# A change to a kernel

A Trainium2 kernel in Tile. Each change is traced through the code before it is run; then its result is given, and at the end why.

## The inputs

From the reference program:

~~~python
D_MODEL = 1024
BATCH = 1
SEQ = 1024
DEPTH = 2
DEC_BATCH = 8
DEC_SEQ = 8
PAST_LEN = 8192
PAGE_SIZE = 128
GM_WIDTH = 1024
GM_GROUPS = 8
GM_GROUP_CH = GM_WIDTH // GM_GROUPS
CHUNK = 128
HEAD_DIM = 64
HEADS_PER_GROUP = 8
DIL_CONFIGS = ((128, 1), (512, 4), (2048, 16))
N_DIL = 3
ATT_QKV_WIDTH = N_DIL * HEADS_PER_GROUP * HEAD_DIM
ATT_OUT_WIDTH = HEADS_PER_GROUP * HEAD_DIM
BAND = 128
ROPE_THETA = 10000.0
RMS_EPS = 1e-6
LN_EPS = 1e-5
NEG = -1e30
kernel_name = 'dilated_gmlp_hybrid_step'
_drawn_inputs = setup_inputs
def setup_inputs(seed: int = 0) -> dict:
    key = jax.random.key(seed)
    ks = jax.random.split(key, 24)
    f32 = jnp.float32
    def nrm(k, shape, scale):
        return scale * jax.random.normal(k, shape, f32)
    in_width = sum(_proj_sizes())
    cshape = lambda win: (DEPTH, DEC_BATCH, min(win, PAST_LEN), 2, HEADS_PER_GROUP, HEAD_DIM)
    return {
        'x_prompt': nrm(ks[0], (BATCH, SEQ, D_MODEL), 1.0),
        'x_sample': nrm(ks[1], (DEC_BATCH, DEC_SEQ, D_MODEL), 1.0),
        'cache_kv_w128': nrm(ks[2], cshape(128), 1.0),
        'cache_kv_w512': nrm(ks[3], cshape(512), 1.0),
        'cache_kv_w2048': nrm(ks[4], cshape(2048), 1.0),
        'c_prompt': nrm(ks[5], (BATCH, D_MODEL), 1.0),
        'c_sample': nrm(ks[6], (DEC_BATCH, D_MODEL), 1.0),
        'w_ada': nrm(ks[7], (DEPTH, D_MODEL, 3 * D_MODEL), 0.5 * D_MODEL ** -0.5),
        'b_ada': nrm(ks[8], (DEPTH, 3 * D_MODEL), 0.01),
        'norm_g': 1.0 + nrm(ks[9], (DEPTH, D_MODEL), 0.05),
        'w_in': nrm(ks[10], (DEPTH, D_MODEL, in_width), D_MODEL ** -0.5),
        'gm_ln_g': 1.0 + nrm(ks[11], (DEPTH, GM_WIDTH), 0.05),
        'gm_ln_b': nrm(ks[12], (DEPTH, GM_WIDTH), 0.02),
        'gm_ws': nrm(ks[13], (DEPTH, GM_GROUPS, CHUNK, CHUNK), CHUNK ** -0.5),
        'gm_bs': 1.0 + nrm(ks[14], (DEPTH, GM_GROUPS, CHUNK), 0.1),
        'w_gm_out': nrm(ks[15], (DEPTH, GM_WIDTH, D_MODEL), GM_WIDTH ** -0.5),
        'w_att_out': nrm(ks[16], (DEPTH, ATT_OUT_WIDTH, D_MODEL), ATT_OUT_WIDTH ** -0.5),
        'w_o': nrm(ks[17], (DEPTH, D_MODEL, D_MODEL), D_MODEL ** -0.5),
        'final_g': 1.0 + nrm(ks[18], (D_MODEL,), 0.05),
    }
def setup_inputs(seed=0):
    import zlib
    import numpy as np
    out = dict(_drawn_inputs(seed))
    spreads = {}
    factors = {'cache_kv_w128': 6.912,
     'cache_kv_w512': 6.9,
     'cache_kv_w2048': 7.074,
     'b_ada': 3.82,
     'gm_ln_b': 2.91,
     'gm_bs': 4.803}
    for name, (base, spread) in spreads.items():
        noise = np.random.default_rng([zlib.crc32(name.encode()), seed]).standard_normal(out[name].shape)
        drawn = base * np.exp(spread * noise) if base else spread * noise
        out[name] = __import__('jax').numpy.asarray(drawn.astype(out[name].dtype))
    for name, factor in factors.items():
        out[name] = (out[name] * factor).astype(out[name].dtype)
    return out
~~~

## The kernel

This version passes the check below. Parts that the changes do not touch are left out, as marked.

~~~python
from collections import deque
from contextlib import ExitStack
import numpy as np
import concourse.bass as bass
import concourse.tile as tile
from concourse import mybir
from concourse._compat import with_exitstack
import concourse._compat as _compat
def _quiet(msg, *args, **kwargs):
    pass
_compat.warn_once_per_call_stack = _quiet
_compat.log.warn_once_per_call_stack = _quiet
try:
    bass.log.warn_once_per_call_stack = _quiet
except Exception:
    pass
FT = mybir.dt.float32
FR = mybir.dt.float32r
AF = mybir.ActivationFunctionType
OP = mybir.AluOpType
AX = mybir.AxisListType
D = 1024
SEQ = 1024
NB = 8
NT = 8
SMP = NB * NT
T = SEQ + SMP
L = 2
PAST = 8192
RMS_EPS = 1e-6
LN_EPS = 1e-5
NEG = -1e30
P0 = (0, 384, 768)
PW = (384, 384, 320)
NP = 3
NSLOT = 21
SLOT = 1152
NH = 8
WARM = 0
XS = 6
RATE = (3.2, 2.8)
SHUF = [(x + 16) % 32 for x in range(32)]
C0 = {"u": 0, "v": 1024, "za": 2048, "q": 3072, "k": 4608, "val": 6144, "zb": 7680, "ga": 8192, "gb": 9216}
CONST = {}
def _col_time():
    c = np.arange(SEQ)
    return 16 * (c % 64) + c // 64
def _group_time(g):
    if g == 2:
        return _col_time()
    x = np.arange(SEQ)
    if g == 1:
        blk, q = x // 128, x % 128
        r4, b, m, i = blk // 2, blk % 2, q // 32, q % 32
        return 16 * (32 * b + i) + r4 + 4 * m
    b, q = x // 128, x % 128
    return 128 * b + 16 * (q % 8) + q // 8
def _head_dim_order():
    p = np.arange(64)
    a, w = p // 32, p % 32
    return (w // 16) * 32 + a * 16 + w % 16
def _chunk_order():
    q = np.arange(128)
    return 16 * (q % 8) + q // 8
def _constants():
    half = 32
    inv = (10000.0 ** (-np.arange(half, dtype=np.float64) / half)).astype(np.float32)
    pos = np.concatenate([_col_time(), np.tile(PAST + np.arange(NT), NB)]).astype(np.float32)
    ang = (inv[:, None] * pos[None, :]).astype(np.float64)
    d = np.tile(_head_dim_order(), 2)
    cos = np.cos(ang)[d % 32].astype(np.float32)
    sin = (np.sin(ang)[d % 32] * np.where(d < 32, -1.0, 1.0)[:, None]).astype(np.float32)
    rope = np.concatenate([cos, sin], axis=1)
    def mask(ok):
        return np.where(ok, 0.0, NEG).astype(np.float32)
    parts = {}
# ... lines 77 to 114 left out
    at, off = {}, 0
    for k, v in parts.items():
        at[k] = (off, v.shape[1])
        off += v.shape[1]
    return rope, np.concatenate(list(parts.values()), axis=1), at
ROPE, PACK, PACK_AT = _constants()
NPACK = PACK.shape[1]
# ... lines 122 to 137 left out
JOBS = _job_list()
def _job_columns(job):
    kind = job[0]
    if kind in ("val", "q", "k"):
        _, g, pr = job
        base = C0[kind] + g * 512 + pr * 128
        if kind == "val":
            return base + np.arange(128)
        d = _head_dim_order()
        return base + np.concatenate([d, 64 + d])
    return C0[kind] + job[1] * 128 + np.arange(128)
class Builder:
    def __init__(self, ctx, tc, a):
# ... lines 151 to 153 left out
        pool = lambda name, bufs, **k: ctx.enter_context(tc.tile_pool(name=name, bufs=bufs, **k))
# ... lines 155 to 168 left out
    def nm(self, s):
        self.nname += 1
        return f"{s}{self.nname}"
    def slot(self, shape, dt=FT, name="s"):
        return self.spool.tile(shape, dt, name=self.nm(name), tag="slot")
    def half(self, shape=(128, 384), dt=FT, name="h"):
        return self.hpool.tile(list(shape), dt, name=self.nm(name), tag="half")
    def sm(self, shape, dt=FT, name="m", bufs=2):
        return self.small.tile(list(shape), dt, name=self.nm(name), tag=name, bufs=bufs)
    PB = {"pj": 3, "s": 2, "pt": 1, "o": 1, "mi": 1}
    def ps(self, tag):
        return self.psum.tile([128, 512], FT, name=self.nm("ps" + tag), tag=tag, bufs=self.PB[tag])
    def act(self, dt=FR):
        return self.apool.tile([128, 2, 8, 384], dt, name=self.nm("act"), tag="act")
    def triple(self, n, dt=FT, name="t3"):
        tiles = [self.slot([128, 3, 384], dt, name) for _ in range(-(-n // 3))]
        return [tiles[i // 3][:, i % 3, :] for i in range(n)]
    def pk(self, name):
        o, w = PACK_AT[name]
        return self.pack[:, o:o + w]
    def copy(self, out, in_):
        self.nc.scalar.activation(out, in_, AF.Copy)
    def split(self, hi, lo, src, eng=None):
        self.nc.scalar.activation(hi, src, AF.Copy)
        if eng == "both":
            m = src.shape[-1] // 2
            for e, c in ((self.nc.gpsimd, slice(m)), (self.nc.vector, slice(m, None))):
                e.tensor_tensor(lo[:, c], src[:, c], hi[:, c].bitcast(FT), op=OP.subtract)
        else:
            (eng or self.nc.vector).tensor_tensor(lo, src, hi.bitcast(FT), op=OP.subtract)
    def load(self, out, in_):
        self.nc.sync.dma_start(out, in_)
    def store(self, out, in_, delay=1):
        self.after(lambda: self.nc.sync.dma_start(out, in_), delay)
    def after(self, fn, delay=1):
        self.later.append([delay, fn])
    def run_later(self):
        keep, go = [], []
        for e in self.later:
            e[0] -= 1
            (go if e[0] <= 0 else keep).append(e)
        self.later = keep
        for e in go:
            e[1]()
    def flush_later(self):
        while self.later:
            self.run_later()
    def start_weights(self):
        a, seq = self.a, []
        for l in range(L):
            for j in range(len(JOBS)):
                seq.append(a["win"][l, j])
            for kind in ("B0", "A0", "B1", "O0", "A1", "B2", "O1", "A2", "O2"):
                if kind[0] == "B":
                    seq += [a["watt"][l, i] for i in range(4)]
                else:
                    w = a["wgm"] if kind[0] == "A" else a["wo"]
                    seq += [w[l, c] for c in range(8)]
        self.wseq, self.wraw, self.whl, self.wi = seq, {}, {}, 0
    def w_load(self, n):
        for i in range(self.wi, min(n, len(self.wseq))):
            if i not in self.wraw and i not in self.whl:
                t = self.slot([128, 1024], name="wraw")
                self.load(t, self.wseq[i])
                self.wraw[i] = t
    def w_split(self, i, eng=None):
        if i in self.wraw and i not in self.whl:
            hi = self.slot([128, 1024], FR, "whi")
            lo = self.slot([128, 1024], FR, "wlo")
            self.split(hi, lo, self.wraw.pop(i), eng or self.nc.gpsimd)
            self.whl[i] = (hi, lo)
    def w_get(self, eng=None):
        i = self.wi
        self.w_load(i + 1)
        self.w_split(i, eng)
        r = self.whl.pop(i)
        self.wi += 1
        return r
    def w_ahead(self, eng=None, n=1):
        for i in range(n):
            self.w_split(self.wi + i, eng)
        self.w_load(self.wi + n + 1)
    def half_stream(self, seq, depth=2, ahead=2, engs=(None,)):
        raws = {}
        def raw(i):
            if i < len(seq):
                n = seq[i].shape[-1]
                raws[i] = self.slot([128, n], name="craw")
                self.load(raws[i], seq[i])
        for i in range(ahead):
            raw(i)
        ready = deque()
        n = 0
        for i in range(len(seq)):
            t = raws.pop(i)
            for o in range(0, t.shape[-1], 512):
                hl = self.slot([128, 2, 512], FR, "chl")
                self.split(hl[:, 0], hl[:, 1], t[:, o:o + 512], engs[n % len(engs)])
                n += 1
                if o + 512 == t.shape[-1]:
                    raw(i + ahead)
                ready.append(hl)
                if len(ready) > depth:
                    hl = ready.popleft()
                    yield hl[:, 0], hl[:, 1]
        while ready:
            hl = ready.popleft()
            yield hl[:, 0], hl[:, 1]
    def scores2(self, l):
        nc, a = self.nc, self.a
        sc2 = self.slot([128, 1024], name="sc2")
        self.sc2 = sc2[:, 0:512].rearrange("p (a b) -> p a b", b=128)
        self.swork = sc2[:, 512:1024]
        tiles = {}
        def raw(i):
            if i < 64:
                t = tiles[i] = self.slot([128, 2, 512], name="kq")
                self.load(t[:, 0], a["kc2"][l, i // 8, i % 8])
                q = self.q2_d[l]
                self.load(t[:, 1], bass.AP(tensor=q.tensor, offset=q.offset + i * 512, ap=[[0, 128], [1, 512]]))
        def reduce(i):
            b, r = i // 8, i % 8
            o = self.sc2[:, b // 2, 64 * (b % 2) + 4 * r:64 * (b % 2) + 64]
            pst = list(o.ap[0])[0]
            o = bass.AP(tensor=o.tensor, offset=o.offset, ap=[[pst, 128], [32, 2], [1, 4]])
            nc.vector.tensor_reduce(o, tiles.pop(i)[:, 0].rearrange("p (q h d) -> p q h d", q=2, h=4), axis=AX.X, op=OP.add)
            self.g2_rows = (i + 1) // 8
        raw(0)
# ... lines 297 to 305 left out
    def bg_step(self):
        for q in (self.bgq, self.urgent):
            if q:
                if next(q[0], StopIteration) is StopIteration:
                    q.popleft()
                return True
        return False
    def attending(self):
        return self.att or any(self.pipe)
    def tick(self, n, rate):
        if n == 1:
            self.g2_advance()
        if n >= 1:
            if self.side and next(self.side[0], StopIteration) is StopIteration:
                self.side.popleft()
        if n == 0 and self.attending():
# ... lines 322 to 325 left out
            if self.att:
                self.att_parts(*self.att[0], "q")
        elif n == 1:
            if self.pipe[1]:
                self.att_b(*self.pipe[1])
            if self.att:
                self.att_parts(*self.att[0], "k")
        elif n == 2 and self.pipe[2]:
            self.att_c(*self.pipe[2])
        if self.attending() or self.side:
# ... lines 336 to 341 left out
    def drain(self, more):
        n = 0
        while more():
            self.run_later()
            for i in range(3):
                self.tick(i, 1)
            n += 1
            if n > 3000:
                raise RuntimeError("background work is missing")
        return n
    def hurry(self):
        while self.urgent:
            yield from self.urgent.popleft()
    def idle(self, n):
        yield from self.hurry()
        for _ in range(n):
            yield
    def g2_advance(self):
        if self.g2 is not None and next(self.g2, StopIteration) is StopIteration:
            self.g2 = None
    def busy(self):
        return self.attending() or self.side or self.bgq or self.urgent or self.later or self.g2
    def setup(self):
        nc, a = self.nc, self.a
        self.credit = 0
        ct = self.cpool.tile([128, 8, 9], FT, name="ct")
        self.load(ct, a["cT"])
        self.pack = self.cpool.tile([128, NPACK], FT, name="pack")
        self.mh = self.cpool.tile([128, 4], FT, name="mh")
        nc.vector.memset(self.mh, -0.5)
        self.lnm = self.cpool.tile([128, 4], FT, name="lnm")
        th = self.half(name="cth")[:, :72]
        nc.scalar.activation(th, ct.rearrange("p a b -> p (a b)"), AF.Tanh, scale=0.5)
        sc = self.half(name="csc")[:, :72].rearrange("p (a b) -> p a b", b=9)
        nc.vector.scalar_tensor_tensor(sc, th.rearrange("p (a b) -> p a b", b=9), 1.0, ct, op0=OP.add, op1=OP.mult)
        nc.vector.tensor_scalar(sc, sc, 0.5, None, op0=OP.mult)
        self.chl = self.cpool.tile([128, 8, 18], FR, name="chl")
        self.split(self.chl[:, :, 0:9], self.chl[:, :, 9:18], sc)
        self.ng = self.cpool.tile([128, 3 * L + 1, 8], FT, name="ng")
        self.bada = self.cpool.tile([128, L, 24], FT, name="bada")
        d = lambda shape, name: self.dram.tile(list(shape), FT, name=name, tag=name)
# ... lines 383 to 393 left out
    def late_consts(self):
        a = self.a
        self.load(self.pack, a["pack"])
        self.load(self.ng, a["ngT"])
        self.load(self.bada, a["badaT"])
    def ada(self, l, parts, *how):
        nc = self.nc
        if l not in self.mods:
            m = {}
            m["mod"] = self.cpool.tile([128, 24, 10], FT, name=f"mod{l}", tag=f"mod{l}")
            m["gs"] = self.cpool.tile([128, 8, 9], FT, name=f"gs{l}", tag=f"gs{l}")
            m["gate"] = self.cpool.tile([128, 8, 9], FT, name=f"gate{l}", tag=f"gate{l}")
            self.mods[l] = m
        m = self.mods[l]
        mod = m["mod"]
        st = self.half_stream([self.a["wada"][l, n, kk] for n in parts for kk in range(4)], *how)
        for n in parts:
            ps = self.ps("mi")
            for k in range(8):
                hi, lo = next(st)
                mm = [(18, hi), (9, lo)]
                for w, t in (mm[::-1] if k == 7 else mm):
                    nc.tensor.matmul(ps[0:w, :], self.chl[:, k, 0:w], t, start=(k == 0 and w == 18),
                                     stop=(k == 7 and w == 18))
                yield
            rows = self.slot([128, 512], name="arow")[0:18]
            self.copy(rows, ps[0:18, :])
            yield
            ps = self.ps("mi")
            for j in range(4):
                nc.tensor.matmul(ps[:, j * 10:j * 10 + 10], rows[:, j * 128:j * 128 + 128], self.pk("sela")[0:18, :],
                                 start=True, stop=True)
            nc.vector.tensor_tensor(mod[:, 4 * n:4 * n + 4, :], ps[:, 0:40].rearrange("p (a b) -> p a b", b=10),
                                    self.bada[:, l, 4 * n:4 * n + 4].unsqueeze(2).to_broadcast([128, 4, 10]), op=OP.add)
            if n in (2, 3):
                c = slice(4 * n - 8, 4 * n - 4)
                nc.vector.scalar_tensor_tensor(m["gs"][:, c], mod[:, 4 * n:4 * n + 4, 0:9], 1.0,
                                               self.ng[:, l, c].unsqueeze(2).to_broadcast([128, 4, 9]),
                                               op0=OP.add, op1=OP.mult)
            if n == 5:
                nc.vector.tensor_scalar(m["gate"], mod[:, 16:24, 0:9], 0.25, None, op0=OP.mult)
            yield
    def sumsq(self, x, c, acc, p):
        nc, w = self.nc, PW[p]
        if c == 0:
            nc.scalar.activation(acc[:, :w], x[:, :w], AF.Square)
        else:
            sq = self.half(name="sq")
            nc.scalar.activation(sq[:, :w], x[:, :w], AF.Square)
            nc.vector.tensor_tensor(acc[:, :w], acc[:, :w], sq[:, :w], op=OP.add)
    def rstd(self, acc, p, tag="mi"):
        nc, w = self.nc, PW[p]
        tw = [128, 128, w - 256]
        ps = self.ps(tag)
        for j in range(3):
            nc.tensor.matmul(ps[0:tw[j], 2 * j:2 * j + 2], acc[:, 128 * j:128 * j + tw[j]], self.pk("ones"),
                             start=True, stop=True)
        r = self.sm([128, 4], name="rstd", bufs=3)
        for s, j0, j1 in (((slice(0, 128), 0, 3),) if tw[2] == 128 else ((slice(0, 128), 0, 2), (slice(0, tw[2]), 2, 3))):
            nc.vector.tensor_scalar(r[s, j0:j1], ps[s, 2 * j0:2 * j1:2], 1.0 / D, RMS_EPS, op0=OP.mult, op1=OP.add)
            nc.gpsimd.tensor_tensor(r[s, j0:j1], r[s, j0:j1], self.mh[s, j0:j1], op=OP.pow)
        return r
    def rstd_bc(self, r, p, tag="mi"):
        tw = [128, 128, PW[p] - 256]
        ps = self.ps(tag)
        ident = self.pk("ident")
        for j in range(3):
            s = slice(0, tw[j])
            self.nc.tensor.matmul(ps[:, 128 * j:128 * j + tw[j]], r[s, j:j + 1].to_broadcast([tw[j], 128]), ident[s, s],
                                  start=True, stop=True)
        return ps
    def make_h(self, l, p, x, rbc, h):
# ... lines 466 to 491 left out
    def move_x(self, x, dram, p, out=False):
        for c in range(0, 8, 3):
            n = min(3, 8 - c)
            tile_part = bass.AP(tensor=x[c].tensor, offset=0, ap=[[SLOT, 128], [384, n], [1, PW[p]]])
            dram_part = dram[:, c:c + n, :]
            self.load(*((dram_part, tile_part) if out else (tile_part, dram_part)))
    def warm_up(self, n):
        z = self.slot([128, 512], name="warm")
        self.nc.vector.memset(z, 0.0)
        ps = self.ps("pj")
        for _ in range(n):
            self.nc.tensor.matmul(ps, z[:, 0:128], z, start=True, stop=True)
# ... lines 504 to 508 left out
        def fetch(p):
            self.move_x(xs[p], self.a["xT"][:, :, P0[p]:P0[p] + PW[p]], p)
        def squares(p, c):
            if c == 0:
                accs[p] = self.half(name="acc")
            self.sumsq(xs[p][c], c, accs[p], p)
# ... lines 515 to 528 left out
        for _ in self.ada(0, (0, 2, 1, 3), 3, 4, (self.nc.gpsimd, None) * 10 + (None,) * 12):
# ... lines 530 to 538 left out
        ps = self.ps("pj")
# ... lines 540 to 553 left out
    def w_job(self, eng=None):
        return [t.rearrange("p (k c) -> p k c", c=128) for t in self.w_get(eng)]
# ... lines 556 to 589 left out
        for (o, x), (_, y) in zip(a1, a2):
# ... lines 591 to 596 left out
    def ev_q(self, l, job, p, ps, st):
        self.ev_rope(l, job, p, ps, st)
        if p == 2:
            t = self.cur["q"] = st["t"]
            if job[1] == 2:
                self.after(lambda: self.rows_out(t, self.q2_d[l][:, job[2] * 128:job[2] * 128 + 128]), 2)
    def ev_k(self, l, job, p, ps, st):
        self.ev_rope(l, job, p, ps, st)
        if p == 2:
            self.cur["k"] = st["t"]
            self.cur["st"] = self.sm([128, 32], name="ast", bufs=3)
            u, g = self.cur, job[1]
            self.after(lambda: self.att.extend((u, b) for b in range(8)), 2)
    def ev_val(self, l, job, p, ps, st):
        _, g, pr = job
# ... lines 612 to 623 left out
    def v_transposes(self, u, t, i):
        nc, ident = self.nc, self.pk("ident")
        if i < 2:
            ps = self.ps("mi")
            for j in range(4):
                b = 4 * i + j
                nc.tensor.transpose(ps[:, j * 128:j * 128 + 128], t[:, b * 128:b * 128 + 128], ident)
            self.split(u["v"][i][:, 0, :], u["v"][i][:, 1, :], ps)
        else:
            self.rows_out(t, self.vn_d[u["l"]][u["g"], :, u["pr"] * 128:u["pr"] * 128 + 128])
    def rows_out(self, t, dst):
        ps = self.ps("mi")
        self.nc.tensor.transpose(ps[0:64, 0:128], t[:, SEQ:T], self.pk("ident"))
        v = self.half(name="vnew")[0:64, 0:128]
        self.copy(v, ps[0:64, 0:128])
        self.store(dst, v)
    def nprev(self, g, b):
        return 0 if g == 2 else (b > 0 if g == 0 else b % 2)
# ... lines 642 to 665 left out
        q, k, st = u["q"], u["k"], u["st"]
# ... lines 667 to 676 left out
        mask = self.pk(f"mask{g}")
# ... lines 678 to 693 left out
        ps = self.ps("pt")
# ... lines 695 to 708 left out
        ps = self.ps("o")
# ... lines 710 to 742 left out
        ps = self.ps("mi")
        nc.tensor.transpose(ps[0:32, 0:128], u["st"], self.pk("ident"))
# ... lines 745 to 761 left out
    def combine(self, l, pr, n0):
# ... lines 763 to 766 left out
        self.load(r, bass.AP(tensor=d.tensor, offset=d.offset, ap=[[128, 16], [4096, 3], [2048, 2], [1, 128]]))
# ... lines 768 to 782 left out
        f = self.f_d[l][pr]
        self.store(bass.AP(tensor=f.tensor, offset=f.offset, ap=[[128, 16], [2048, 3], [1, 128]]), e)
        yield
        yield
        y = self.slot([128, SEQ], name="y")
        for c0 in (0, 384, 768):
            w = min(384, SEQ - c0)
            ft = self.slot([128, 3, 384], name="f")
            for g in range(3):
                self.load(ft[:, g, :w], bass.AP(tensor=f.tensor, offset=f.offset + g * 2048 + c0,
                                                ap=[[1024, 2], [0, 64], [1, w]]))
            yield
            for i, g in enumerate((2, 1, 0)):
# ... lines 796 to 798 left out
                else:
                    nc.vector.tensor_tensor(ft[:, g, :w], o, ft[:, g, :w], op=OP.mult)
                    nc.vector.tensor_tensor(y[:, c0:c0 + w], y[:, c0:c0 + w], ft[:, g, :w], op=OP.add)
            yield
        self.y[l, pr] = y
    def tanh_half(self, ps, w):
        th = self.half(name="th")[:, :w]
        self.nc.scalar.activation(th, ps, AF.Tanh, scale=0.5)
        return th
    def silu2(self, ps, w, name="z2"):
        th = self.tanh_half(ps, w)
        z = self.half(name=name)[:, :w]
        self.nc.vector.scalar_tensor_tensor(z, th, 1.0, ps, op0=OP.add, op1=OP.mult)
        return z
    def ev_zb(self, l, job, p, ps, st):
# ... lines 814 to 817 left out
        z = self.silu2(ps, w)
        wp = min(w, SEQ - P0[p])
        s = slice(P0[p], P0[p] + wp)
        self.nc.vector.tensor_tensor(y[:, s], y[:, s], z[:, :wp], op=OP.mult)
        if p == 2:
            self.nc.vector.tensor_copy(self.zbs[:, c, :], z[:, wp:w])
            self.store(self.yb_d[l][c][:, :SEQ], y)
            del self.y[l, c]
            if c == 3:
                del self.cos, self.sin, self.oacc, self.cur
    def ev_g(self, l, c, p, ps, i):
        th = self.tanh_half(ps, PW[p])
        self.store(self.gs_d[l][p][:, c, i, :], th)
    def ev_ga(self, l, job, p, ps, st):
        self.ev_g(l, job[1], p, ps, 0)
    def ev_gb(self, l, job, p, ps, st):
        self.ev_g(l, job[1], p, ps, 1)
    def ev_v(self, l, job, p, ps, st):
        c = job[1]
        if p == 0:
            self.sp[c] = self.slot([128, T], name="sp")
        for o, x in self.group_views(self.sp[c], ps, 0, p):
            self.nc.scalar.activation(o, x, AF.Gelu_apprx_tanh)
        if c == 7 and p == 2:
            self.urgent.append(self.gmlp(l))
    def gmlp(self, l):
        nc, a, ident = self.nc, self.a, self.pk("ident")
        lng, lnb = self.ng[:, L + 1 + l], self.ng[:, 2 * L + 1 + l]
        ones = self.pk("ones")
        sp = self.sp
        off = a["bsP"].offset + l * 1536
        for n in (8, 0, 1, 2, 3, 4, 5, 6, 7):
            if n == 8:
                wsb = self.slot([128, 2, 8, 64], name="wsb")
                wm, bs = wsb[0:64, 0], wsb[:, 1]
                self.load(wm, a["wmS"][l])
                self.load(bs, bass.AP(tensor=a["bsP"].tensor, offset=off + 1024, ap=[[0, 128], [1, 512]]))
            elif n == 0:
                wm = self.slot([128, 8, 128], name="wm")
                self.load(wm, a["wmT"][l])
                bs = self.slot([128, 8, 128], name="bs")
                self.load(bs, bass.AP(tensor=a["bsP"].tensor, offset=off, ap=[[0, 128], [1, 1024]]))
            if n in (8, 0):
                for _ in range(4):
                    yield
                w = 64 if n else 128
                r = slice(0, w)
                mask = self.pk("wsmask")[r] if n else self.pk("wmask")
                nc.vector.tensor_tensor(wm, wm, mask.unsqueeze(1).to_broadcast([w, 8, w]), op=OP.mult)
                yield
                yield
                per = 512 // w
                for i in range(8 // per):
                    ps = self.ps("s")
                    nc.tensor.matmul(ps, ones[r, 0:1].to_broadcast([w, 128]),
                                     wm[:, per * i:per * i + per].rearrange("p a b -> p (a b)"), start=True, stop=True)
                    for c in range(per):
                        o = bs[:, per * i + c]
                        nc.vector.scalar_tensor_tensor(o, ps[:, w * c:w * c + w], lnb[:, per * i + c:per * i + c + 1], o,
                                                       op0=OP.mult, op1=OP.add)
                yield
            rows, tok = (128, slice(128 * n, 128 * n + 128)) if n < 8 else (64, slice(SEQ, T))
            r = slice(0, rows)
            s = [self.ps("s") for _ in range(2)]
            for c in range(8):
                nc.tensor.transpose(s[c // 4][r, 128 * (c % 4):128 * (c % 4) + 128], sp[c][:, tok], ident)
            bn = self.sm([128, 2, 6], name="bn")
            mv = self.sm([128, 4], name="mv")
            for i in range(2):
                nc.vector.bn_stats(bn[r, i], s[i][r])
            nc.vector.bn_aggr(mv[r, 0:2], bn[r].rearrange("p a b -> p (a b)"))
            nc.vector.tensor_scalar(mv[r, 2:3], mv[r, 1:2], LN_EPS, None, op0=OP.add)
            nc.gpsimd.tensor_tensor(mv[r, 3:4], mv[r, 2:3], self.mh[r, 0:1], op=OP.pow)
            yield
            vn = self.slot([128, D], name="vn")
            for i in range(2):
                nc.vector.tensor_scalar(vn[r, 512 * i:512 * i + 512], s[i][r], mv[r, 0:1], mv[r, 3:4],
                                        op0=OP.subtract, op1=OP.mult)
            if n == 8:
                for i in range(2):
                    cs = slice(512 * i, 512 * i + 512)
                    g = self.slot([128, 2, 512], name="lng")
                    for e, x in enumerate((a["lng"], a["lnb"])):
                        self.load(g[r, e], bass.AP(tensor=x.tensor, offset=x.offset + l * D + 512 * i, ap=[[0, rows], [1, 512]]))
                    nc.vector.tensor_tensor(g[r, 0], g[r, 0], vn[r, cs], op=OP.mult)
                    nc.vector.tensor_tensor(g[r, 0], g[r, 0], g[r, 1], op=OP.add)
                    self.store(a["ogm"][l][:, cs], g[r, 0])
            yield
            yield
            o = [self.ps("pt"), self.ps("o")]
            for c in range(8):
                nc.tensor.matmul(o[c // 4][:, 128 * (c % 4):128 * (c % 4) + rows], vn[r, 128 * c:128 * c + 128],
                                 wm[:, c, :], start=True, stop=True)
            for c in range(8):
                nc.vector.scalar_tensor_tensor(sp[c][:, tok], o[c // 4][:, 128 * (c % 4):128 * (c % 4) + rows],
                                               lng[:, c:c + 1], bs[:, c],
                                               op0=OP.mult, op1=OP.add)
            yield
        self.gm_done = True
    def ev_za(self, l, job, p, ps, st):
        self.zz[p] = self.silu2(ps, PW[p], "zz")
    def ev_u(self, l, job, p, ps, st):
        nc, c, w = self.nc, job[1], PW[p]
        self.drain(lambda: not self.gm_done)
        gu = self.half(name="gu")[:, :w]
        nc.scalar.activation(gu, ps, AF.Gelu_apprx_tanh)
        nc.vector.tensor_tensor(gu, gu, self.zz.pop(p), op=OP.mult)
        for o, x in self.group_views(self.sp[c], gu, 0, p):
            nc.vector.tensor_tensor(x, x, o, op=OP.mult)
        self.store(self.ya_d[l][p][:, c, :], gu)
    def sample(self, l):
        nc, a, ident = self.nc, self.a, self.pk("ident")
        whole = self.apool.tile([128, 6144], FR, name=self.nm("qb"), tag="act")
        big = whole[:, 0:1792]
# ... lines 932 to 934 left out
        work = self.swork
        ysb = self.sm([64, 8, SMP], name="ysb", bufs=1)
        for t, d in ((qs, self.qs_d[l]), (kn, self.kn_d[l])):
            self.load(t, d.rearrange("c p t -> p c t"))
        nc.gpsimd.memset(whole[:, 0:1792].bitcast(FT), 0.0)
        nc.vector.memset(whole[:, 1792:3584].bitcast(FT), 0.0)
        pstep = list(big.ap[0])[0]
        def diag(off, ap, h2):
            v = big[64 * h2:64 * h2 + 64]
            return bass.AP(tensor=v.tensor, offset=v.offset + off, ap=[[pstep, 64]] + ap)
        seq = []
        for rg in range(4):
            for x in ("k", "v"):
                for b in (2 * rg, 2 * rg + 1):
                    if x == "v":
                        seq += [a["vc2"][l, b, i] for i in range(4)]
                    seq += [a[x + "c1"][l, b, i] for i in range(2)] + [a[x + "c0"][l, b]]
        st = self.half_stream(seq)
        rows = work[:, 0:408]
        yield from self.idle(10)
        for rg in range(4):
            for b2 in range(2):
                b = 2 * rg + b2
                cols = slice(8 * b, 8 * b + 8)
                for h2 in range(2):
                    for o, ap, src in self.q_places(qs, slice(64 * h2, 64 * h2 + 64), cols, h2):
                        hi, lo = diag(o, ap, h2), diag(o + 32, ap, h2)
                        self.copy(hi, src)
                        nc.vector.tensor_tensor(lo, src, hi.bitcast(FT), op=OP.subtract)
                knh = self.sm([128, 2, 12, 8], FR, name="knh", bufs=1)
                self.split(knh[:, 0], knh[:, 1], kn[:, :, cols])
                yield from self.idle(3)
                s = [self.ps("s") for _ in range(2)]
                for i in range(5):
                    hi, lo = next(st)
                    g = 1 if i < 4 else 0
                    base = 256 * i
                    for kt in range(4):
                        first = i in (0, 4) and kt % 2 == 0
                        last = kt % 2 == 1 and i in (3, 4)
                        c = slice(kt * 128, kt * 128 + 128)
                        mm = [(64, hi), (32, lo)]
                        for m, t in (mm[::-1] if last else mm):
                            nc.tensor.matmul(s[kt // 2][0:m, (g - 1) % 2 * 128:(g - 1) % 2 * 128 + 128],
# ... lines 979 to 989 left out
                for qd in range(2):
                    t = self.sm([32, 280], name="slo", bufs=1)
                    self.copy(t, s[qd][32:64, 0:280])
                    nc.vector.tensor_tensor(rows[64 * b2 + 32 * qd:64 * b2 + 32 * qd + 32, 0:280], s[qd][0:32, 0:280], t,
                                            op=OP.add)
                yield
                yield from self.hurry()
            while self.g2 is not None and self.g2_rows < 2 * rg + 2:
                self.g2_advance()
            pp = self.ps("mi")
            nc.tensor.transpose(pp[:, 0:128], self.sc2[:, rg], ident)
            self.copy(rows[:, 280:408], pp[:, 0:128])
            mx = self.sm([128, 4], name="smx")
            nc.vector.tensor_tensor_reduce(out=rows, in0=rows, in1=self.pk("smask"), scale=1.0, scalar=-3e38,
                                           op0=OP.add, op1=OP.max, accum_out=mx[:, 0:1])
            nc.vector.tensor_scalar(mx[:, 1:2], mx[:, 0:1], -0.125, None, op0=OP.mult)
            nc.scalar.activation(rows, rows, AF.Exp, bias=mx[:, 1:2], scale=0.125, accum_out=mx[:, 2:3])
            nc.vector.reciprocal(mx[:, 3:4], mx[:, 2:3])
            nc.vector.tensor_scalar(rows, rows, mx[:, 3:4], None, op0=OP.mult)
            yield from self.idle(4)
            pp = self.ps("mi")
            for g, o in ((0, 128), (1, 0), (2, 280)):
                nc.tensor.transpose(pp[:, 128 * g:128 * g + 128], rows[:, o:o + 128], ident)
            nc.tensor.transpose(pp[0:24, 384:512], rows[:, 256:280], ident)
            pn = self.half([128, 384], name="pn")
            nn = self.half([128, 384], name="pnn")
# ... lines 1016 to 1018 left out
            for b2 in range(2):
# ... lines 1020 to 1022 left out
                for g in range(3):
                    self.load(vraw[8 * g:8 * g + 8], self.vn_d[l][g, 8 * b:8 * b + 8, :])
                self.split(vw[:, 0], vw[:, 1], vraw)
                for o, src in self.p_places(pt2, pt1, pn, nn, b2):
                    hi, lo = o[0], o[1]
                    self.copy(hi, src)
                    nc.vector.tensor_tensor(lo, src, hi.bitcast(FT), op=OP.subtract)
                yield from self.idle(3)
                ob = self.ps("pt")
                for m, e in ((128, 0), (64, 1)):
# ... lines 1033 to 1063 left out
    def q_places(self, qs, pr, cols, h2):
        out = []
        for g in range(3):
            src = qs[pr, 4 * g:4 * g + 4, cols].rearrange("p (a b) t -> p a b t", b=2)
            out.append((1024 + 256 * g + h2, [[128, 2], [66, 2], [4, 8]], src))
            if g == 1:
                for f in range(2):
                    out.append((16 * f + h2, [[128, 2], [66, 2], [260, 4]], src[:, :, :, 4 * f:4 * f + 4]))
        return out
    def p_places(self, pt2, pt1, pn, nn, b2):
        out = []
        def at(t, off, ap, rows=128):
            pst = list(t.ap[0])[0]
            return [bass.AP(tensor=t.tensor, offset=t.offset + off + e, ap=[[pst, rows]] + ap) for e in (0, 64)]
        src = lambda g: pn[:, 128 * g + 64 * b2:128 * g + 64 * b2 + 64].rearrange("p (q t h) -> p q t h", q=2, h=4)
        out.append((at(pt2, 0, [[32, 2], [132, 8], [1, 4]]), src(2)))
        for f in range(2):
            out.append((at(pt1, 16 * f, [[32, 2], [132, 4], [1, 4]]), src(1)[:, :, 4 * f:4 * f + 4, :]))
        out.append((at(pt1, 512, [[1, 64]]), pn[:, 64 * b2:64 * b2 + 64]))
        out.append((at(pt1, 640, [[1, 64]], 24), nn[0:24, 64 * b2:64 * b2 + 64]))
        return out
    def prep(self, src, nk, p, hi, lo):
        for k0 in range(0, nk, 3):
            n = min(3, nk - k0)
            t = self.slot([128, 3, 384], name="prep")
            self.load(t[:, :n, :PW[p]], src(k0, n))
            yield
            for k in range(k0, k0 + n):
                self.split(hi[k][:, :PW[p]], lo[k][:, :PW[p]], t[:, k - k0, :PW[p]])
                yield
    def products(self, ps, w, ws, hs, nk):
        n = 0
        for k in range(nk):
            for a, b in ((0, 0), (0, 1), (1, 0)):
                self.nc.tensor.matmul(ps[:, :w], ws[a][:, k, :], hs[b][k][:, :w], start=(n == 0), stop=(n == 3 * nk - 1))
                n += 1
    def prep_b(self, l, p, yb):
        t = self.triple(8, FR, "ybh")
        yb[p] = (t[:4], t[4:])
        s = slice(P0[p], P0[p] + PW[p])
        yield from self.prep(lambda k0, n: self.yb_d[l][k0:k0 + n, :, s].rearrange("c p t -> p c t"), 4, p, *yb[p])
# ... lines 1105 to 1110 left out
        def step(n=1):
            self.run_later()
            for _ in range(n):
                if work and next(work[0], StopIteration) is StopIteration:
                    work.popleft()
        pend = {}
        def start(name, gen):
            def run():
                yield from gen
                del pend[name]
                yield
            pend[name] = True
            work.append(run())
        def need(name):
            while name in pend:
                step()
        def prep_a(p):
            t = self.act()
            ya[p] = [[t[:, e, k, :] for k in range(8)] for e in range(2)]
            yield from self.prep(lambda k0, n: self.ya_d[l][p][:, k0:k0 + n, :], 8, p, *ya[p])
        def gate_load(p, c, i, gt):
            if c < 8:
                n = min(3, 8 - c)
                t = self.slot([128, 3, 384], name="gt")
                self.load(t[:, :n, :PW[p]], self.gs_d[l][p][:, c:c + n, i, :])
                for j in range(n):
                    gt[c + j] = t[:, j, :PW[p]]
# ... lines 1138 to 1259 left out
    def run(self):
# ... lines 1261 to 1265 left out
        for l in range(L):
# ... lines 1267 to 1273 left out
            self.oacc = self.apool.tile([128, 6, SEQ], FT, name=self.nm("oacc"), tag="act")
# ... lines 1275 to 1310 left out
INS = ("xT", "cT", "pack", "rope", "ngT", "badaT", "wada", "win", "watt", "wgm", "wo", "lng", "lnb", "wmT", "wmS", "bsP",
       "kc2", "kc1", "kc0", "vc2", "vc1", "vc0")
OUTS = {"oy": (128, 8, T), "ok": (L, 3, 4, 128, T), "ov": (L, 3, 4, 128, T), "ogm": (L, SMP, D)}
@with_exitstack
def kernel_body(ctx: ExitStack, tc: tile.TileContext, aps):
    Builder(ctx, tc, aps).run()
def _layout(x_prompt, x_sample, cache_kv_w128, cache_kv_w512, cache_kv_w2048, c_prompt, c_sample, w_ada, b_ada, norm_g,
# ... lines 1318 to 1347 left out
    bs = f(gm_bs)
    o["bsP"] = cc(np.concatenate([bs[:, :, co].reshape(L, -1), np.tile(bs[:, :, :8], (1, 1, 8)).reshape(L, -1)], axis=1))
# ... lines 1350 to 1364 left out
def kernel(**inputs):
# ... lines 1366 to 1372 left out
    for name in INS:
        x = laid[name]
        arrays[f"in_{name}_dram"] = x
        aps[name] = nc.dram_tensor(f"in_{name}_dram", x.shape, _mybir.dt.from_np(x.dtype), kind="ExternalInput").ap()
    for name, shape in OUTS.items():
        aps[name] = nc.dram_tensor(f"out_{name}_dram", shape, FT, kind="ExternalOutput").ap()
# ... lines 1379 to 1399 left out
~~~

## The check

Each version is built for the chip and then run in the instruction-level simulator with its race detector on. The run must end, and the outputs must be finite and agree with the reference within bounds. A version can fail by a data race, a semaphore race, a deadlock, NaN or inf, wrong values, a read of memory that it has not written, or a refusal by the build. The simulator fills memory that was never written with NaN and refuses most reads of bytes that still belong to an earlier tile. Tile gives a tile its slot at its first write; tiles of one tag take their slots in the order in which the code first writes them, while other ready work may be reordered; a deadlock over slots is found when the kernel is built.

## Change 1, to the kernel above

~~~diff
--- before.py
+++ after.py
@@ -257,6 +257,7 @@
                 self.load(raws[i], seq[i])
         for i in range(ahead):
             raw(i)
+        yield
         ready = deque()
         n = 0
         for i in range(len(seq)):
@@ -268,6 +269,8 @@
                 if o + 512 == t.shape[-1]:
                     raw(i + ahead)
                 ready.append(hl)
+                if n == depth:
+                    yield
                 if len(ready) > depth:
                     hl = ready.popleft()
                     yield hl[:, 0], hl[:, 1]
@@ -407,6 +410,10 @@
         m = self.mods[l]
         mod = m["mod"]
         st = self.half_stream([self.a["wada"][l, n, kk] for n in parts for kk in range(4)], *how)
+        for _ in range(2):
+            next(st)
+            for _ in range(0 if how else 3):
+                yield
         for n in parts:
             ps = self.ps("mi")
             for k in range(8):
@@ -846,38 +853,42 @@
         ones = self.pk("ones")
         sp = self.sp
         off = a["bsP"].offset + l * 1536
-        for n in (8, 0, 1, 2, 3, 4, 5, 6, 7):
+        con = {}
+        def tokens(n):
+            return (slice(0, 128), slice(128 * n, 128 * n + 128)) if n < 8 else (slice(0, 64), slice(SEQ, T))
+        def constants(n):
             if n == 8:
                 wsb = self.slot([128, 2, 8, 64], name="wsb")
                 wm, bs = wsb[0:64, 0], wsb[:, 1]
                 self.load(wm, a["wmS"][l])
                 self.load(bs, bass.AP(tensor=a["bsP"].tensor, offset=off + 1024, ap=[[0, 128], [1, 512]]))
-            elif n == 0:
+            else:
                 wm = self.slot([128, 8, 128], name="wm")
                 self.load(wm, a["wmT"][l])
                 bs = self.slot([128, 8, 128], name="bs")
                 self.load(bs, bass.AP(tensor=a["bsP"].tensor, offset=off, ap=[[0, 128], [1, 1024]]))
-            if n in (8, 0):
-                for _ in range(4):
-                    yield
-                w = 64 if n else 128
-                r = slice(0, w)
-                mask = self.pk("wsmask")[r] if n else self.pk("wmask")
-                nc.vector.tensor_tensor(wm, wm, mask.unsqueeze(1).to_broadcast([w, 8, w]), op=OP.mult)
+            con[n] = wm, bs
+            yield from steps(4)
+            w = 64 if n else 128
+            r = slice(0, w)
+            mask = self.pk("wsmask")[r] if n else self.pk("wmask")
+            nc.vector.tensor_tensor(wm, wm, mask.unsqueeze(1).to_broadcast([w, 8, w]), op=OP.mult)
+            yield from steps(2)
+            per = 512 // w
+            for i in range(8 // per):
+                ps = self.ps("s")
+                nc.tensor.matmul(ps, ones[r, 0:1].to_broadcast([w, 128]),
+                                 wm[:, per * i:per * i + per].rearrange("p a b -> p (a b)"), start=True, stop=True)
+                for c in range(per):
+                    o = bs[:, per * i + c]
+                    nc.vector.scalar_tensor_tensor(o, ps[:, w * c:w * c + w], lnb[:, per * i + c:per * i + c + 1], o,
+                                                   op0=OP.mult, op1=OP.add)
+            yield
+        def steps(n):
+            for _ in range(n):
                 yield
-                yield
-                per = 512 // w
-                for i in range(8 // per):
-                    ps = self.ps("s")
-                    nc.tensor.matmul(ps, ones[r, 0:1].to_broadcast([w, 128]),
-                                     wm[:, per * i:per * i + per].rearrange("p a b -> p (a b)"), start=True, stop=True)
-                    for c in range(per):
-                        o = bs[:, per * i + c]
-                        nc.vector.scalar_tensor_tensor(o, ps[:, w * c:w * c + w], lnb[:, per * i + c:per * i + c + 1], o,
-                                                       op0=OP.mult, op1=OP.add)
-                yield
-            rows, tok = (128, slice(128 * n, 128 * n + 128)) if n < 8 else (64, slice(SEQ, T))
-            r = slice(0, rows)
+        def stats(n):
+            r, tok = tokens(n)
             s = [self.ps("s") for _ in range(2)]
             for c in range(8):
                 nc.tensor.transpose(s[c // 4][r, 128 * (c % 4):128 * (c % 4) + 128], sp[c][:, tok], ident)
@@ -888,7 +899,9 @@
             nc.vector.bn_aggr(mv[r, 0:2], bn[r].rearrange("p a b -> p (a b)"))
             nc.vector.tensor_scalar(mv[r, 2:3], mv[r, 1:2], LN_EPS, None, op0=OP.add)
             nc.gpsimd.tensor_tensor(mv[r, 3:4], mv[r, 2:3], self.mh[r, 0:1], op=OP.pow)
-            yield
+            return s, mv
+        def normalise(n, s, mv):
+            r, _ = tokens(n)
             vn = self.slot([128, D], name="vn")
             for i in range(2):
                 nc.vector.tensor_scalar(vn[r, 512 * i:512 * i + 512], s[i][r], mv[r, 0:1], mv[r, 3:4],
@@ -898,21 +911,37 @@
                     cs = slice(512 * i, 512 * i + 512)
                     g = self.slot([128, 2, 512], name="lng")
                     for e, x in enumerate((a["lng"], a["lnb"])):
-                        self.load(g[r, e], bass.AP(tensor=x.tensor, offset=x.offset + l * D + 512 * i, ap=[[0, rows], [1, 512]]))
+                        self.load(g[r, e], bass.AP(tensor=x.tensor, offset=x.offset + l * D + 512 * i, ap=[[0, 64], [1, 512]]))
                     nc.vector.tensor_tensor(g[r, 0], g[r, 0], vn[r, cs], op=OP.mult)
                     nc.vector.tensor_tensor(g[r, 0], g[r, 0], g[r, 1], op=OP.add)
                     self.store(a["ogm"][l][:, cs], g[r, 0])
-            yield
-            yield
+            return vn
+        def spatial(n, vn):
+            r, tok = tokens(n)
+            wm, bs = con[8 if n == 8 else 0]
+            rows = r.stop
             o = [self.ps("pt"), self.ps("o")]
             for c in range(8):
                 nc.tensor.matmul(o[c // 4][:, 128 * (c % 4):128 * (c % 4) + rows], vn[r, 128 * c:128 * c + 128],
                                  wm[:, c, :], start=True, stop=True)
             for c in range(8):
                 nc.vector.scalar_tensor_tensor(sp[c][:, tok], o[c // 4][:, 128 * (c % 4):128 * (c % 4) + rows],
-                                               lng[:, c:c + 1], bs[:, c],
-                                               op0=OP.mult, op1=OP.add)
+                                               lng[:, c:c + 1], bs[:, c], op0=OP.mult, op1=OP.add)
+        before = None
+        yield from constants(8)
+        for n in (8, 0, 1, 2, 3, 4, 5, 6, 7):
+            sm = stats(n)
             yield
+            if before:
+                spatial(*before)
+            yield
+            before = n, normalise(n, *sm)
+            if n == 8:
+                yield from constants(0)
+            yield from steps(1)
+        yield
+        spatial(*before)
+        yield
         self.gm_done = True
     def ev_za(self, l, job, p, ps, st):
         self.zz[p] = self.silu2(ps, PW[p], "zz")
@@ -951,7 +980,11 @@
                     seq += [a[x + "c1"][l, b, i] for i in range(2)] + [a[x + "c0"][l, b]]
         st = self.half_stream(seq)
         rows = work[:, 0:408]
-        yield from self.idle(10)
+        yield from self.idle(6)
+        next(st)
+        yield from self.idle(2)
+        next(st)
+        yield from self.idle(2)
         for rg in range(4):
             for b2 in range(2):
                 b = 2 * rg + b2
@@ -963,7 +996,7 @@
                         nc.vector.tensor_tensor(lo, src, hi.bitcast(FT), op=OP.subtract)
                 knh = self.sm([128, 2, 12, 8], FR, name="knh", bufs=1)
                 self.split(knh[:, 0], knh[:, 1], kn[:, :, cols])
-                yield from self.idle(3)
+                yield from self.idle(3 if b else 5)
                 s = [self.ps("s") for _ in range(2)]
                 for i in range(5):
                     hi, lo = next(st)
~~~

### Trace

1. The hunks in order.
- `half_stream`: a bare `yield` after the first loads, and another at `n == depth`. Tag "slot".
- `ada`: two `next(st)`, with three yields after each if `how` is empty.
- `gmlp`: split into `constants`, `steps`, `stats`, `normalise`, `spatial`. Tags "slot", "s", "pt", "o", "bn", "mv".
- `gmlp` loop: `spatial` of the previous block now follows `stats` of the current one, and `constants(0)` follows `normalise(8)`.
- `sample`: `idle(10)` becomes 6, `next`, 2, `next`, 2. The later `idle(3)` becomes 5 for b = 0.

2. Does each consumer absorb exactly two empty yields? Take depth 2, ahead 2. `raw(0)` and `raw(1)` run, then yield 1. At i=0, o=0, n becomes 1. At o=512, n becomes 2, `raw(2)` is issued, `ready` holds two, and yield 2 occurs. On resumption `len(ready) > depth` is 2 > 2, false. The next half makes 3 and pops half 0. `n` only grows, so `n == depth` is met once. The first real pair therefore comes at the third `next`, and halves follow in their old order to the final `while ready`.

3. `ada` with `3, 4, (...)`: depth 3, so yield 2 comes at i=1, o=0, when n is 3. `if o + 512 == t.shape[-1]` is false there, and the load for i=5 follows at o=512. The 4 parts give 16 raws and 32 halves, and the engine tuple has 20 + 12 = 32 entries. With `how` non-empty `range(0)` adds no yield, so the printed head of the loop `for _ in self.ada(0, ...)` counts the same steps. Both empty values are discarded by bare `next(st)`.

4. `sample`: two `next(st)` precede `hi, lo = next(st)`, so no None is unpacked. Each `seq` entry is cut in 512 pieces by `for o in range(0, t.shape[-1], 512)`, and yield 2 comes whether the first entry gives one half or two. Other callers of `half_stream` in the left-out lines cannot be seen; the two printed ones are both adapted.

5. Are the new closures defined before use? `constants(8)` is first driven after every `def`. `steps` is a generator defined below it, but it is looked up when called. `con[n] = wm, bs` is set before `spatial` reads `con[8 if n == 8 else 0]`. Keys 8 and 0 are the only ones made, and n=1..7 read key 0, which is set during trip n=8.

6. Operands of trip n=8: `tokens(8)` gives `slice(0, 64)` and `slice(1024, 1088)`, so `rows = r.stop` is 64. `wm` is `wsb[0:64, 0]`, [64, 8, 64], and lhsT `vn[0:64, 128 columns]` matches it at K=64. The output has 64 columns. The layer norm load's `[0, 64]` equals the old `rows`, because it runs only under `n == 8`. For n=0..7 rows is 128 and wm is [128, 8, 128]. The broadcast mask shape is `w` = 64 or 128 as before.

7. Does any block read `sp` after it was overwritten? Order: stats(8), normalise(8), constants(0), stats(0), spatial(8), normalise(0), stats(1), spatial(0), and finally stats(7), spatial(6), normalise(7), spatial(7). stats(0) reads columns 0:128 and spatial(8) writes 1024:1088. stats(4) reads 512:640 and spatial(3) writes 384:512. Each column block is transposed before its own spatial write and by no later block. All nine are written before `self.gm_done = True`, and `ev_u` drains on that flag.

8. PSUM tag "s" has two banks. stats(n) takes both, and they stay until normalise(n), now across two yields with a spatial between. Could spatial need "s"? It takes only "pt" and "o", one each, and consumes them without a yield. Could `constants(0)` meet live "s" tiles? Argument evaluation `normalise(n, *sm)` finishes before `yield from constants(0)`, so stats(8)'s banks are already read.

9. Could other work take "s" during the two yields? `sample` enters its own "s" span after `self.idle(...)`, which begins with `hurry`, and that runs a suspended `gmlp` to its end. Attention may allocate "s" between yields; its lines are left out. The old code also yielded between filling `s` and reading it, on all nine trips. The new window is longer, but of the same kind. A cycle could come from a slot tile fed by those scores ahead of `vn`; the printed lines do not show one.

10. `mv` and `bn` have two buffers. `mv(n)` is made after normalise(n-1) last read `mv(n-1)`, since spatial does not read `mv`. One is live at a time.

11. Slots, of which there are `NSLOT` = 21. The old gmlp held at most wm, bs, vn beside `sp`, plus the two short-lived `lng` tiles. Now wsb, vn(8), wm and bs are live together, one more, and the `lng` tiles' stores are delayed by one `run_later`. Is `vn` doubled? spatial(before) precedes normalise(n), so no. After spatial(8) wsb is free and the count is again three. `vn(8)` and wsb are released by spatial(8), which requires stats(0) only in code order, and requires wm/bs not at all. If wm or bs waits for a slot, spatial(8) is ready work that needs no new slot tile and may be scheduled earlier.

12. `sample` holds two raws, then three raws or two plus two halves, over its last idles. The old code already entered `hurry` after each b with the stream's raws and halves alive, so gmlp beside a filled stream is not new. The `ada` stream is filled up to six steps before its first matmul. Those matmuls need "mi" and `self.chl`, not further slots from another generator. The full total depends on left-out attention and weight code, and cannot be formed.

13. Engines: no instruction is moved to another engine. The GpSimd `pow` still works on SBUF operands `mv` and `self.mh`. PSUM reads stay on VectorE. The matmuls keep `start=True, stop=True` per column block, nothing accumulates, and a later `first_mm` clears bits and not data, as the Trainium skill's PSUM page states.

14. Weighing: no value, index or shape fault appears. The riskiest new access is `spatial(8)` using wsb and vn(8) across `constants(0)`; it is closed by `con[8 if n == 8 else 0]` and by spatial needing no new slot. What remains is slot or "s" pressure against unseen attention code, which would show as a build deadlock. The forecast is a pass.

Verdict before the run: it passes the check (chance of passing: 75 in 100).

### Result

The version deadlocked.

~~~text
DeadlockException: Deadlock detected!
Tile wlo1866_11728 (needed by I-11730, InstTensorTensor from kernel.py::198) is waiting for a slot of tag 'slot' of pool 'slots' (bufs=21); all of that tag's slots are held by bs1864_11719, chl1839_11511, chl1841_11532, craw1838_11493, craw1842_11535, lng1861_11707, lng1862_11712, sc21205_7085, sp1681_10246, sp1699_10395, sp1725_10625, sp1746_10815, sp1770_10980, sp1790_11118, sp1808_11259, sp1828_11394, vn1860_11704, whi1865_11727, wm1863_11717, wraw1847_11594, wsb1849_11598.
If the tiles on a line above must be live at the same time, raise bufs= for their tag or give some of them another tag.
  line 1412, in kernel: with _tile.TileContext(nc) as tc:
~~~

## Trying a fix

The message shows all 21 slots held when `wlo1866` asks: eight `sp`, `sc2`, two `craw`, two `chl`, `wraw`, `whi`, and six tiles of `gmlp`: `wsb1849`, `vn1860`, `lng1861`, `lng1862`, `wm1863`, `bs1864`. The change calls `constants(0)` directly after `normalise(8)`, so the loads of `wm` and `bs` come before `spatial(8)`, the last user of `wsb` and `vn`, and before the delayed stores of both `lng` tiles. The old order held four of these six, then released `wsb` and `vn` before it took the new pair. Step 11 counted one more tile and trusted `spatial(8)` to be scheduled early, which the run refutes. The repair has to place `spatial(8)` ahead of `constants(0)`; the two original yields before it also let the stores be issued. Blocks 0 to 7 keep the new overlap, and `con` and the prefilled streams stay.

~~~diff
--- before.py
+++ after.py
@@ -938,4 +938,8 @@
             before = n, normalise(n, *sm)
             if n == 8:
+                yield from steps(2)
+                spatial(*before)
+                before = None
+                yield
                 yield from constants(0)
             yield from steps(1)
~~~

`wsb` and `vn(8)` now have their last uses in the code before `wm` and `bs` are written, as in the passing kernel, which removes two slots from the failing peak. `before = None` keeps block 8 from being written twice. From block 0 on, `gmlp` holds `wm`, `bs` and one `vn`. The remaining risk is the longer life of `vn` and of the "s" banks, and the streams filled earlier beside unseen attention tiles; a pass is more likely. Chance of passing: 72 in 100.

The patched version passed the check.

The run confirms that placing `spatial(8)`, with the yields around it, ahead of `constants(0)` cures the slot deadlock, with the stream prefill kept; it was not run on a chip. It does not separate the new order, which frees `wsb` and `vn`, from the added yields, which may let the `lng` stores go out first. "The repair has to place" is too strict: the message also names a larger `bufs=` or another tag. It gives up only the overlap of block 8's spatial work with the new constants and `stats(0)`. "let the stores be issued" is likely at most, since it rests on left-out lines that call `run_later`.

## Why change 1 failed

The rule that decides the case comes from the message: a tile must wait while every slot of its tag is held. Before the change, the loop put the last readers of block 8's weights and normalised rows ahead of the first writes of the next constants, so the release did not depend on the scheduler pulling later code forward. The message does not print what kept `spatial(8)` from running ahead; that its work stood in order behind the blocked work is likely.

On a chip. The build stops while the instructions are being ordered, so no program exists and nothing reaches a chip.

The trace in hindsight. Step 11 went wrong in its base as well as in its sum: it compared with `wm`, `bs`, `vn` and set the `lng` pair aside as "short-lived", although both were still held at the point that mattered. Being free of a slot request does not show that `spatial(8)` will be issued ahead of earlier code, and step 14 repeated that as the closing line.

Of the two alternatives in step 12 only the second is right, and "three raws" does not occur: at the second empty yield a depth-2, ahead-2 stream holds two raws and two halves, four slots. It noted the early fill, but never added it to the eight `sp` tiles and a weight job's raw, high and low tiles against `NSLOT = 21`. The printed `slot` calls give most of that sum. The patched version passes with the prefill in place, so the prefill alone was not too much. Steps 11, 12 and 14 did point at slot pressure, but rated it below a pass.

To carry over. When a software-pipelined rewrite moves the last reader of a tile behind the allocation of its successor's tiles, recount every live tile of the shared tag at that point, including prefilled streams and tiles whose delayed store is pending. Do not rely on the scheduler to pull the releasing work forward.
